# A change to a kernel

A Trainium2 kernel in Tile for eight cores. Each change is traced through the code before it is run; then its result is given, and at the end why.

## The inputs

From the reference program:

~~~python
D_MODEL = 1024
BATCH = 1
SEQ = 1024
DEPTH = 1
HEAD_DIM = 64
DIL_GROUPS = ((128, 1), (512, 4), (2048, 16))
N_GROUPS = 3
HEADS_PER_GROUP = 4
N_ATTN_HEADS = N_GROUPS * HEADS_PER_GROUP
ATTN_W = N_ATTN_HEADS * HEAD_DIM
ATTN_OUT_W = HEADS_PER_GROUP * HEAD_DIM
BLK = 128
SGU_CHUNK = 128
SGU_GROUPS = 4
SGU_W = 512
SGU_GROUP_W = SGU_W // SGU_GROUPS
N_BRANCH = 2
IN_W = 3 * ATTN_W + 2 * SGU_W + N_BRANCH * D_MODEL
MEM_LEN = 256
MEM_HEADS = 4
MEM_HEAD_DIM = 128
MEM_W = MEM_HEADS * MEM_HEAD_DIM
D_FF = -(-8 * D_MODEL // (3 * 256)) * 256
EPS = 1e-6
kernel_name = "hybrid_dilated_attn_sgu_gated_block"
_drawn_inputs = setup_float32
def setup_float32(seed: int = 0) -> dict:
    key = jax.random.key(0)
    ks = jax.random.split(key, 24)
    f32 = jnp.float32
    def nrm(k, shape, scale):
        return jax.random.normal(k, shape, f32) * scale
    def gain(k, shape):
        return 1.0 + 0.02 * jax.random.normal(k, shape, f32)
    L = DEPTH
    return {
        "x": nrm(ks[0], (BATCH, SEQ, D_MODEL), 1.0),
        "mem": nrm(ks[1], (BATCH, MEM_LEN, D_MODEL), 1.0),
        "g_mix": gain(ks[2], (L, D_MODEL)),
        "w_in": nrm(ks[3], (L, D_MODEL, IN_W), D_MODEL ** -0.5),
        "b_gate": nrm(ks[4], (L, N_BRANCH * D_MODEL), 0.1),
        "w_sgu_spatial": nrm(ks[5], (L, SGU_GROUPS, SGU_CHUNK, SGU_CHUNK), 0.5 * SGU_CHUNK ** -0.5),
        "b_sgu_spatial": 1.0 + nrm(ks[6], (L, SGU_GROUPS, SGU_CHUNK), 0.1),
        "g_sgu": gain(ks[7], (L, SGU_W)),
        "w_branch_attn": nrm(ks[8], (L, ATTN_OUT_W, D_MODEL), ATTN_OUT_W ** -0.5),
        "w_branch_sgu": nrm(ks[9], (L, SGU_W, D_MODEL), SGU_W ** -0.5),
        "w_out": nrm(ks[10], (L, D_MODEL, D_MODEL), D_MODEL ** -0.5),
        "g_cross": gain(ks[11], (L, D_MODEL)),
        "g_mem": gain(ks[12], (L, D_MODEL)),
        "w_q_cross": nrm(ks[13], (L, D_MODEL, MEM_W), D_MODEL ** -0.5),
        "w_kv_cross": nrm(ks[14], (L, D_MODEL, 2 * MEM_W), D_MODEL ** -0.5),
        "w_o_cross": nrm(ks[15], (L, MEM_W, D_MODEL), MEM_W ** -0.5),
        "g_ffn": gain(ks[16], (L, D_MODEL)),
        "w_gate_up": nrm(ks[17], (L, D_MODEL, 2 * D_FF), D_MODEL ** -0.5),
        "w_down": nrm(ks[18], (L, D_FF, D_MODEL), D_FF ** -0.5),
        "g_final": gain(ks[19], (D_MODEL,)),
    }
def setup_float32(seed=0):
    import zlib
    import numpy as np
    out = dict(_drawn_inputs(seed))
    spreads = {}
    factors = {'g_mix': 5.16,
     'b_gate': 3.449,
     'g_sgu': 8.0,
     'g_cross': 8.0,
     'g_mem': 8.0,
     'g_ffn': 11.137,
     'g_final': 8.031}
    for name, (base, spread) in spreads.items():
        noise = np.random.default_rng([zlib.crc32(name.encode()), seed]).standard_normal(out[name].shape)
        drawn = base * np.exp(spread * noise) if base else spread * noise
        out[name] = __import__('jax').numpy.asarray(drawn.astype(out[name].dtype))
    for name, factor in factors.items():
        out[name] = (out[name] * factor).astype(out[name].dtype)
    return out
def setup_inputs():
    return {k: jnp.asarray(v).astype(jnp.bfloat16) for k, v in setup_float32(0).items()}
~~~

## The kernel

This version passes the check below. Parts that the changes do not touch are left out, as marked.

~~~python
import math
import numpy as np
import ml_dtypes
import concourse.bass as bass
from concourse import mybir
from concourse.libnrt import PhysicalAddress
from concourse.replica_groups import logical_to_physical_core_id
from concourse.kernels.custom_comms.operand import get_peer_info
BF = mybir.dt.bfloat16
H = mybir.dt.float16
F32 = mybir.dt.float32
ACT = mybir.ActivationFunctionType
ALU = mybir.AluOpType
AX = mybir.AxisListType
G8 = [list(range(8))]
DIL = (1, 4, 16)
WIN = (128, 512, 2048)
EPS = 1e-6
NEG = -1e30
BLK = [(2, 3), (2, 2), (1, 2), (0, -1), (1, 1), (2, 1), (0, 0), (0, 1), (1, 0), (2, 0)]
FIRST = {0: 6, 1: 3, 2: 1, 3: 0}
def _slopes():
    def pow2(n):
        start = 2.0 ** (-8.0 / n)
        return [start ** (i + 1) for i in range(n)]
    s = pow2(8) + pow2(16)[0::2][:4]
    return np.array(sorted(s, reverse=True), dtype=np.float32).reshape(3, 4)
def _bias_table():
    sl = _slopes()
    out = np.zeros((8, 128, 10, 128), np.float32)
    i = np.arange(128)
    for core in range(8):
        p, h = core // 4, core % 4
        tq = 2 * i + p
        for b, (g, dlt) in enumerate(BLK):
            if g == 0 and dlt == -1:
                own = 2 * np.arange(64) + p
                oth = 2 * np.arange(64) + (1 - p)
                tk = np.concatenate([own, oth]) - 128
            elif g == 0:
                tk = 2 * i + (p if dlt == 0 else 1 - p)
            else:
                tk = 2 * i + p - 256 * dlt
            d = tq[:, None] - tk[None, :]
            ok = (d >= 0) & (d % DIL[g] == 0) & (d // DIL[g] <= WIN[g] // DIL[g])
            out[core, :, b, :] = np.where(ok, -sl[g, h] * d, NEG)
    return out
def _tril_mask():
    sp = np.concatenate([2 * np.arange(64) + 1, 2 * np.arange(64)])
    tp = np.concatenate([2 * np.arange(64), 2 * np.arange(64) + 1])
    return (tp[None, :] >= sp[:, None]).astype(np.float32)
def _phys(logical, node):
    return PhysicalAddress.from_phys(logical_to_physical_core_id(logical, node), node_id=node)
def input_shard_spec():
    return {"w_kv_cross": (None, None, ("core_a", "core_b", "hbm"))}
def kernel(tc, ins, outs):
    nc = tc.nc
    cst = np.zeros((128, 384), np.float32)
    cst[:, 0:128] = np.eye(128)
    cst[:, 128:256] = _tril_mask()
    cst[:, 256:384] = 1.0 / 128
    cst_d = nc.inline_tensor(cst.astype(np.float16), name="cst")
    bias_d = nc.inline_tensor(_bias_table().reshape(8, 128, 1280), name="biastab")
    ncd = nc.allow_non_contiguous_dma(reason="small vectors and permuted rows")
    ET = mybir.EngineType
    with ncd, tc.manual_schedule(engines={ET.PE, ET.Activation, ET.DVE, ET.SP}), tc.sbuf_pool(name="keep", bufs=1) as kp, tc.sbuf_pool(name="slots", bufs=1) as sp, \
            tc.psum_pool(name="psum", bufs=1) as ps:
        def slot(i, shape, name, dt=BF):
            return sp.tile(shape, dt, name=name, tag=f"s{i}", bufs=1)
        ident = kp.tile([128, 384], H, name="ident")
        eyeb = kp.tile([128, 128], BF, name="eyeb")
        gv = kp.tile([24, 128], BF, name="gv")
        gT = kp.tile([128, 24], F32, name="gT")
        bgh = kp.tile([128, 2], F32, name="bgh")
        bgl = kp.tile([128, 2], BF, name="bgl")
        gfb = kp.tile([128, 1024], BF, name="gfb")
        xo = kp.tile([128, 1024], BF, name="xo")
        xT = kp.tile([128, 8, 128], BF, name="xT")
        wba = kp.tile([128, 2, 1024], BF, name="wba")
        gr = kp.tile([128, 8, 2, 128], H, name="gr")
        uvr = kp.tile([128, 8, 128], H, name="uvr")
        yr = kp.tile([64, 8, 64], H, name="yr")
        kva = kp.tile([128, 8, 256], H, name="kva")
        mB = kp.tile([128, 8, 128], H, name="mB")
        kvs = kp.tile([128, 256], H, name="kvs")
        yT = kp.tile([64, 512], H, name="yT")
        y2 = kp.tile([128, 2, 128], H, name="y2")
        mA = kp.tile([128, 8, 128], H, name="mA")
        mg = kp.tile([128, 8, 128], H, name="mg")
        st = kp.tile([128, 64], F32, name="st")
        dum = kp.tile([128, 2], F32, name="dum")
        xs = [slot(i, [128, 4, 1024], f"xs{i}") for i in range(2)]
        aT = [slot(4 + i, [128, 8, 512], f"aT{i}", H) for i in range(2)]
        wbs = slot(6, [128, 4, 1024], "wbs")
        wout = [slot(7 + i, [128, 8, 512], f"wout{i}") for i in range(2)]
        wq = slot(9, [128, 8, 512], "wq")
        mem = kp.tile([128, 2, 1024], BF, name="mem")
        nc.sync.dma_start(out=ident[:], in_=cst_d[:, :])
        nc.sync.dma_start(out=mem[:], in_=ins["mem"][0].rearrange("(t p) d -> p t d", p=128))
        nhalf = kp.tile([128, 8], F32, name="nhalf")
        nc.gpsimd.memset(nhalf[:], -0.5)
        ones = kp.tile([128, 128], F32, name="ones")
        ones1 = kp.tile([1, 128], BF, name="ones1")
        nc.gpsimd.memset(ones1[:], 1.0)
        gfr = kp.tile([1, 1024], BF, name="gfr")
        onesh = kp.tile([128, 2], H, name="onesh")
# ... lines 107 to 110 left out
        def rsqrt(dst, ms, w=1):
            nc.gpsimd.tensor_scalar(out=dst, in0=ms, scalar1=EPS, scalar2=None, op0=ALU.add)
            nc.gpsimd.tensor_tensor(out=dst, in0=dst, in1=nhalf[:, 0:w], op=ALU.pow)
        with tc.sbuf_pool(name="pa", bufs=1) as pa, tc.sbuf_pool(name="pw", bufs=2) as pw:
            w1 = pa.tile([128, 8, 576], BF, name="w1")
            wuv = pa.tile([128, 8, 128], BF, name="wuv")
            wgl = pa.tile([128, 8, 256], BF, name="wgl")
            wkv = pa.tile([128, 8, 128], BF, name="wkv")
            gmv = pa.tile([128, 8], BF, name="gmv")
            gm = pa.tile([128, 8], F32, name="gm")
            mT = pa.tile([128, 8, 256], BF, name="mT")
            wkvg = pa.tile([128, 8, 128], H, name="wkvg")
            bias = pa.tile([128, 10, 128], F32, name="bias")
            qA = pa.tile([128, 512], H, name="qA")
            qC = pa.tile([128, 512], H, name="qC")
            kp0 = pa.tile([128, 1024], H, name="kp0")
            kp1 = pa.tile([128, 512], H, name="kp1")
            kp2 = pa.tile([128, 512], H, name="kp2")
            v0 = pa.tile([128, 12, 128], H, name="v0")
            v12 = pa.tile([128, 4, 2, 128], H, name="v12")
            uvs = pa.tile([128, 8, 128], H, name="uvs")
            gts = pa.tile([128, 8, 2, 128], H, name="gts")
            junk = pa.tile([128, 1024], BF, name="junk")
            junk2 = pa.tile([128, 1024], BF, name="junk2")
            rB = pa.tile([128, 512], F32, name="rB")
            gsb = pa.tile([128, 512], BF, name="gsb")
            bsb = pa.tile([1, 4, 128], BF, name="bsb")
            wsn = pa.tile([128, 4, 128], BF, name="wsn")
            wsp = pa.tile([128, 4, 128], BF, name="wsp")
            wsT = pa.tile([128, 4, 128], H, name="wsT")
            vn = pa.tile([128, 4, 128], H, name="vn")
            wsR = pa.tile([128, 4, 128], H, name="wsR")
            ys = pa.tile([128, 4, 128], H, name="ys")
            pid = nc.sync.partition_id()
            par = pid // 4
            hd = pid % 4
            xv = ins["x"][0].rearrange("(t i p) d -> i t p d", p=2, i=128)
            wi = ins["w_in"][0].rearrange("(k p) n -> p k n", p=128)
            def load_x(half):
                sel = par if half == 0 else 1 - par
                for t in range(4):
                    nc.sync.dma_start(out=xs[half][:, t, :],
                                      in_=xv[:, t, bass.ds(sel, 1), :].rearrange("i o d -> i (o d)"))
            wig = ins["w_in"][0][:, 0:2304].rearrange("(k p) (z h n) -> p k z h n", p=128, h=4, n=64)
            def load_w1(dst, zs, ks=slice(0, 8)):
                for i, z in enumerate(zs):
                    nc.sync.dma_start(out=w1[:, ks, dst + 64 * i:dst + 64 * i + 64],
                                      in_=wig[:, ks, z, bass.ds(hd, 1), :].rearrange("p k o n -> p k (o n)"))
            def load(dst, name):
                nc.sync.dma_start(out=dst, in_=ins[name][0].rearrange("(k p) n -> p k n", p=128))
            for i, n in enumerate(("g_mix", "g_cross", "g_ffn")):
                nc.scalar.dma_start(out=gv[8 * i:8 * i + 8, :], in_=ins[n][0].rearrange("(k p) -> k p", p=128))
            load_x(0)
            nc.scalar.dma_start(out=gfr[:], in_=ins["g_final"][:].unsqueeze(0))
            load_w1(0, (0, 1), slice(0, 4))
            load_w1(0, (0, 1), slice(4, 8))
            load_w1(128, (2, 5, 4, 3))
            load_x(1)
            nc.sync.dma_start(out=wuv[:], in_=wi[:, :, bass.ds(pid * 128 + 2304, 128)])
            load_w1(384, (6, 7, 8))
            nc.sync.dma_start(out=gmv[:], in_=ins["g_mem"][0].rearrange("(p k) -> p k", p=128))
            nc.sync.dma_start(out=bgl[:], in_=ins["b_gate"][0, bass.ds(pid * 256, 256)].rearrange("(k p) -> p k", p=128))
            nc.sync.dma_start(out=wkv[:], in_=ins["w_kv_cross"][0].rearrange("(p k) n -> p k n", p=128))
            nc.sync.dma_start(out=bias[:], in_=bias_d[bass.ds(pid, 1), :, :].rearrange("o p (b f) -> p (o b) f", b=10))
            nc.sync.dma_start(out=wgl[:], in_=wi[:, :, bass.ds(pid * 256 + 3328, 256)])
            wsv = ins["w_sgu_spatial"][0].rearrange("g (i p) s -> p i g s", p=2)
            for p in range(2):
                nc.sync.dma_start(out=wsn[64 * p:64 * p + 64, :, :], in_=wsv[p])
            nc.sync.dma_start(out=bsb[:].rearrange("p a b -> p (a b)"), in_=ins["b_sgu_spatial"][0].rearrange("g t -> (g t)").unsqueeze(0))
            nc.sync.dma_start(out=gsb[:], in_=ins["g_sgu"][0].unsqueeze(0).to_broadcast([128, 512]))
            load(wbs[:], "w_branch_sgu")
            load(wba[:], "w_branch_attn")
            xc = ins["x"][0].rearrange("(c i p) d -> i c p d", p=2, i=64)
            for p in range(2):
                nc.sync.dma_start(out=xo[64 * p:64 * p + 64, :],
                                  in_=xc[:, bass.ds(pid, 1), p, :].rearrange("i o d -> i (o d)"))
            nc.vector.memset(junk2[:], 0.0)
            wps = ps.tile([128, 512], F32, name="mm", tag="w", bufs=4)
            for _ in range(8):
                nc.tensor.matmul(wps[:], lhsT=junk2[:, 0:128], rhs=junk2[:, 0:512], start=True, stop=True)
            nc.vector.tensor_copy(eyeb[:], ident[:, 0:128])
            def vectors():
                gps = ps.tile([128, 24], BF, name="gps", tag="w", bufs=4)
                nc.tensor.transpose(gps[:], gv[:], eyeb[0:24, 0:24])
                nc.vector.tensor_copy(gT[:], gps[:])
# ... lines 196 to 200 left out
            def stats_x(half):
                for t in range(4 - half):
                    c = 4 * half + t
                    nc.scalar.activation(out=junk[:], in_=xs[half][:, t, :], func=ACT.Square, scale=1.0 / 32, accum_out=st[:, c:c + 1])
            xn = slot(2, [128, 4, 1024], "xn", H)
            def norm_x():
                rsqrt(st[:, 12:16], st[:, 4:8], 4)
                for t in range(4):
                    nc.vector.tensor_scalar(out=xn[:, t, :], in0=xs[1][:, t, :], scalar1=st[:, 12 + t:13 + t], scalar2=None, op0=ALU.mult)
            xt2 = {}
            def trans_x(half):
                dt = H if half else BF
                big = ps.tile([128, 6, 512], dt, name="xt", tag="q4", bufs=1)
                small = xt2[0] if half == 0 else ps.tile([128, 2, 512], dt, name="xt2", tag="w", bufs=4)
                xsrc, eye = (xn, ident[:, 0:128]) if half else (xs[0], eyeb[:])
                for t in range(4):
                    if half == 0 and t == 2:
                        vectors()
                    for k in range(8):
                        dst = big[:, k] if k < 6 else small[:, k - 6]
                        nc.tensor.transpose(dst[:, t * 128:(t + 1) * 128], xsrc[:, t, k * 128:(k + 1) * 128], eye)
                for k in range(8):
                    dst = aT[half][:, k, :]
                    if k < 6:
                        nc.vector.tensor_scalar(out=dst, in0=big[:, k], scalar1=gT[:, k:k + 1], scalar2=None, op0=ALU.mult)
                    else:
                        nc.scalar.activation(out=dst, in_=small[:, k - 6], func=ACT.Copy, scale=gT[:, k:k + 1])
            def bcast_r():
                rsqrt(st[:, 8:12], st[:, 0:4], 4)
                diag = pw.tile([128, 512], F32, name="tmp")
                nc.vector.tensor_tensor(out=diag[:].rearrange("p (a b) -> p a b", a=4), in0=ident[:, 0:128].unsqueeze(1).to_broadcast([128, 4, 128]),
                                        in1=st[:, 8:12].unsqueeze(2).to_broadcast([128, 4, 128]), op=ALU.mult)
                o = ps.tile([128, 512], F32, name="mm", tag="w", bufs=4)
                nc.tensor.matmul(o[:], lhsT=ones[:], rhs=diag[:], start=True, stop=True)
                nc.scalar.copy(rB[:], o[:])
            def mulr(dst, o, p0, p1, scale=1.0):
                nc.vector.scalar_tensor_tensor(out=dst, in0=o[p0:p1, :], scalar=scale, in1=rB[p0:p1, :], op0=ALU.mult, op1=ALU.mult)
            def mmT(w, c0, half):
                o = ps.tile([128, 512], F32, name="mm", tag="w", bufs=4)
                for k in range(8):
                    nc.tensor.matmul(o[:], lhsT=w[:, k, c0:c0 + 128], rhs=aT[half][:, k, :], start=(k == 0), stop=(k == 7))
                return o
            def uv(half):
                o = mmT(wuv, 0, half)
                tmp = o
                if half == 0:
                    tmp = pw.tile([128, 512], F32, name="tmp")
                    mulr(tmp[:], o, 0, 128)
                nc.scalar.activation(out=uvs[:, :, half * 64:(half + 1) * 64], in_=tmp[:].rearrange("p (s f) -> p s f", s=8), func=ACT.Gelu_apprx_tanh)
            def own_v(t2):
                o = ps.tile([128, 2, 192], F32, name="mm", tag="w", bufs=4)
                for t in range(2):
                    for k in range(8):
                        nc.tensor.matmul(o[:, t, :], lhsT=aT[0][:, k, (2 * t2 + t) * 128:(2 * t2 + t + 1) * 128], rhs=w1[:, k, 384:576],
                                         start=(k == 0), stop=(k == 7))
                for t in range(2):
                    tt = 2 * t2 + t
                    r = st[:, 8 + tt:9 + tt]
                    for d, a, rr in ((v12[:, tt, :, 0:64], o[:, t, 64:192].rearrange("p (a b) -> p a b", a=2), r), (v0[:, tt, 0:64], o[:, t, 0:64], r),
                                     (v0[0:64, 8 + tt, 0:64], o[64:128, t, 0:64], r[64:128])):
                        if t2 == 0:
                            nc.vector.tensor_scalar(out=d, in0=a, scalar1=rr, scalar2=None, op0=ALU.mult)
                        else:
                            nc.scalar.activation(out=d, in_=a, func=ACT.Copy, scale=rr)
            def mem_stats():
                for t in range(2):
                    nc.scalar.activation(out=junk[:], in_=mem[:, t, :], func=ACT.Square, scale=1.0 / 32, accum_out=st[:, 16 + t:17 + t])
                rsqrt(st[:, 18:20], st[:, 16:18], 2)
            def mem_weights():
                nc.gpsimd.tensor_copy(gm[:], gmv[:])
                for k in range(8):
                    nc.vector.tensor_scalar(out=wkvg[:, k, :], in0=wkv[:, k, :], scalar1=gm[:, k:k + 1], scalar2=None, op0=ALU.mult)
            def mem_trans():
                for k4 in range(2):
                    tp = ps.tile([128, 4, 256], BF, name="mm", tag="w", bufs=4)
                    if k4 == 0:
                        xt2[0] = ps.tile([128, 2, 512], BF, name="xt2", tag="w", bufs=4)
                    for k in range(4):
                        for t in range(2):
                            nc.tensor.transpose(tp[:, k, t * 128:(t + 1) * 128], mem[:, t, 4 * k4 + k::8], eyeb[:])
                    nc.vector.tensor_copy(mT[:, 4 * k4:4 * k4 + 4, :], tp[:])
            def mem_kv():
                o = ps.tile([128, 2, 128], F32, name="mm", tag="w", bufs=4)
                for t in range(2):
                    for k in range(8):
                        nc.tensor.matmul(o[:, t, :], lhsT=mT[:, k, t * 128:(t + 1) * 128], rhs=wkvg[:, k, :], start=(k == 0), stop=(k == 7))
                for t in range(2):
                    nc.scalar.activation(out=kvs[:, t * 128:(t + 1) * 128], in_=o[:, t, :], func=ACT.Copy, scale=st[:, 18 + t:19 + t])
                with tc.collective(replica_groups=G8, shared_outs=[kva[:]], sems=1, stream="kv") as cc:
                    (recv,) = cc.sems
                    inc = cc.remote_dma_broadcast_einops(kva[:], kvs[:], remote_sem=recv, repeat="R p f -> S p R f")
                    cc.wait_inc(recv, inc, acquire=[kva[:]])
            mem_trans()
            for n in range(2):
                o = ps.tile([128, 512], F32, name="gfp", tag="w", bufs=4)
# ... lines 296 to 305 left out
            nc.vector.tensor_tensor_reduce(out=junk2[:], in0=xs[1][:, 3, :], in1=xs[1][:, 3, :], scale=1.0 / 1024, scalar=0.0,
                                           op0=ALU.mult, op1=ALU.add, accum_out=st[:, 7:8])
            stats_x(1)
            o = mmT(w1, 256, 0)
# ... lines 310 to 312 left out
            mem_stats()
            uv(0)
            own_v(0)
            trans_x(1)
            own_v(1)
            mem_weights()
            uv(1)
            nc.scalar.copy(wout[0][0:1, 0, 0:2], dum[0:1, 0:2])
            nc.scalar.activation(out=dum[:, 1:2], in_=dum[:, 0:1], func=ACT.Exp)
            with tc.collective(replica_groups=G8, shared_outs=[uvr[:]], sems=1, stream="uv") as cc:
                (recv,) = cc.sems
                inc = cc.remote_dma_broadcast_einops(uvr[:], uvs[:], remote_sem=recv, rearrange="R p S f -> S p R f")
                cc.wait_inc(recv, inc, acquire=[uvr[:]])
            o = mmT(w1, 320, 1)
            nc.scalar.copy(kp0[0:64, 512:1024], o[0:64, :])
            vT = pw.tile([128, 512], H, name="tmp")
            nc.scalar.copy(vT[64:128, :], o[64:128, :])
            mem_kv()
            o = ps.tile([128, 4, 64], H, name="mm", tag="w", bufs=4)
            for t in range(4):
                nc.tensor.transpose(o[:, t, :], vT[64:128, t * 128:(t + 1) * 128], ident[64:128, 64:128])
            nc.vector.tensor_copy(v0[:, 4:8, 0:64], o[:])
            nc.vector.tensor_copy(v0[64:128, 8:12, 0:64], o[64:128])
            Ps, PTs = {}, {}
            def scores(*js):
                big = ps.tile([128, 16, 128], F32, name="sc", tag="q4", bufs=1)
                scs = [big[:, 6:16] if j == 0 else big[:, 0:10] for j in js]
                for j, sc in zip(js, scs):
                    scores_mm(j, sc)
                for j, sc in zip(js, scs):
                    soft(j, sc)
            def scores_mm(j, sc):
                f = FIRST[j]
                for b in range(f, 10):
                    g, dl = BLK[b]
                    if g == 0:
                        c = 2 * j - 1
                        if dl == -1:
                            rhs = kp0[:].rearrange("p (q n) -> p q n", q=2)[:, :, c * 64:(c + 1) * 64]
                        else:
                            rhs = kp0[:, dl * 512 + j * 128:dl * 512 + (j + 1) * 128]
                        lhs = qA
                    elif g == 1:
                        rhs, lhs = kp1[:, (j - dl) * 128:(j - dl + 1) * 128], qA
                    else:
                        rhs, lhs = kp2[:, (j - dl) * 128:(j - dl + 1) * 128], qC
                    nc.tensor.matmul(sc[:, b, :], lhsT=lhs[:, j * 128:(j + 1) * 128], rhs=rhs, start=True, stop=True)
            def soft(j, sc):
                f = FIRST[j]
                S = pw.tile([128, 10, 128], F32, name="S")
                nc.vector.tensor_tensor_reduce(out=S[:, f:, :], in0=sc[:, f:, :], in1=bias[:, f:, :], scale=-1.0, scalar=3e38,
                                               op0=ALU.add, op1=ALU.min, accum_out=st[:, 20 + j:21 + j])
                P = pw.tile([128, 10, 128], H, name="P", bufs=4)
                nc.scalar.activation(out=P[:, f:, :], in_=S[:, f:, :], func=ACT.Exp, bias=st[:, 20 + j:21 + j], scale=-1.0,
                                     accum_out=st[:, 24 + j:25 + j])
                Ps[j] = P
            def normP(j):
                f = FIRST[j]
                nc.vector.reciprocal(st[:, 28 + j:29 + j], st[:, 24 + j:25 + j])
                nc.vector.tensor_scalar(out=Ps[j][:, f:, :], in0=Ps[j][:, f:, :], scalar1=st[:, 28 + j:29 + j], scalar2=None, op0=ALU.mult)
            def transP(j):
                f = FIRST[j]
                PT = pw.tile([128, 10, 128], H, name="PT")
                for lo, hi in ((f, 5), (max(5, f), 10)):
                    if hi <= lo:
                        continue
                    tp = ps.tile([128, 5, 128], H, name="tp", tag="w", bufs=4)
                    for b in range(lo, hi):
                        nc.tensor.transpose(tp[:, b - lo, :], Ps[j][:, b, :], ident[:, 0:128])
                    if lo < 5 or j == 0:
                        nc.vector.tensor_copy(PT[:, lo:hi, :], tp[:, 0:hi - lo, :])
                    else:
                        nc.scalar.copy(PT[:, lo:hi, :], tp[:, 0:hi - lo, :])
                PTs[j] = PT
            def pv(j):
                f = FIRST[j]
                yp = ps.tile([128, 128], F32, name="mm", tag="w", bufs=4)
                for b in range(f, 10):
                    g, dl = BLK[b]
                    if g == 0:
                        lhs = v0[:, (7 if dl == -1 else 4 * dl) + j, :]
                    elif g == 1:
                        lhs = v12[:, j - dl, 0, :]
                    else:
                        lhs = v12[:, j - dl, 1, :]
                    nc.tensor.matmul(yp[:], lhsT=lhs, rhs=PTs[j][:, b, :], start=(b == f), stop=(b == 9))
                nc.vector.tensor_copy(yT[:, j * 128:(j + 1) * 128], yp[0:64, :])
            def gate_mm(m, half):
                return mmT(wgl, m * 128, half)
            def gate_ev(o, m, half):
                tmp = o
                if half == 0:
                    tmp = pw.tile([128, 512], F32, name="tmp")
                    mulr(tmp[:], o, 0, 128)
                nc.scalar.activation(out=gts[:, :, m, half * 64:(half + 1) * 64], in_=tmp[:].rearrange("p (s f) -> p s f", s=8),
                                     func=ACT.Tanh, bias=bgh[:, m:m + 1], scale=0.5)
            def gate(m, half):
                gate_ev(gate_mm(m, half), m, half)
            def send_gates():
                with tc.collective(replica_groups=G8, shared_outs=[gr[:]], sems=1, stream="gate") as cc:
                    (recv,) = cc.sems
                    inc = cc.remote_dma_broadcast_einops(gr[:].rearrange("p r m f -> p r (m f)"), gts[:].rearrange("p r m f -> p r (m f)"),
                                                         remote_sem=recv, rearrange="R p S f -> S p R f")
                    cc.wait_inc(recv, inc, acquire=[gr[:]])
            def spatial_w():
                tp = ps.tile([128, 4, 128], BF, name="mm", tag="w", bufs=4)
                for g in range(4):
                    nc.tensor.transpose(tp[:, g, :], wsp[:, g, :], eyeb[:])
                nc.vector.tensor_tensor(out=wsT[:], in0=tp[:], in1=ident[:, 128:256].unsqueeze(1).to_broadcast([128, 4, 128]), op=ALU.mult)
# ... lines 422 to 428 left out
            def sgu_norm():
                vp = ps.tile([128, 4, 128], H, name="mm", tag="w", bufs=4)
                for g in range(4):
                    nc.tensor.transpose(vp[:, g, :], uvr[:, 4 + g, :], ident[:, 0:128])
                nc.scalar.activation(out=junk[:, 0:512], in_=vp[:].rearrange("p a b -> p (a b)"), func=ACT.Square, scale=512 ** -0.5, accum_out=st[:, 32:33])
                vps_.append(vp)
                rsqrt(st[:, 33:34], st[:, 32:33])
            vps_ = []
            def sgu_v():
                vp = vps_[0]
                nc.vector.tensor_tensor(out=vn[:].rearrange("p a b -> p (a b)"), in0=vp[:].rearrange("p a b -> p (a b)"), in1=gsb[:], op=ALU.mult)
            def sgu_scale():
                nc.vector.tensor_scalar(out=wsR[:], in0=wsT[:], scalar1=st[:, 33:34], scalar2=None, op0=ALU.mult)
            def sgu_mix():
                mix = ps.tile([128, 512], F32, name="mm", tag="w", bufs=4)
                nc.tensor.matmul(mix[:], lhsT=ones1[:], rhs=gfr[:, 0:512], start=True, stop=False)
                for g in range(4):
                    nc.tensor.matmul(mix[:, g * 128:(g + 1) * 128], lhsT=vn[:, g, :], rhs=wsR[:, g, :], start=False, stop=(g == 3))
                mixs.append(mix)
            mixs = []
            def sgu_out():
                nc.vector.tensor_tensor(out=ys[:].rearrange("p a b -> p (a b)"), in0=mixs[0][:], in1=uvr[:, 0:4, :].rearrange("p a b -> p (a b)"), op=ALU.mult)
            def branch_b(hf):
                o = ps.tile([128, 4, 128], F32, name="mm", tag="w", bufs=4)
                for m in range(4):
                    for kk in range(4):
                        nc.tensor.matmul(o[:, m, :], lhsT=wbs[:, kk, (hf * 4 + m) * 128:(hf * 4 + m + 1) * 128], rhs=ys[:, kk, :], start=(kk == 0), stop=(kk == 3))
                return o
            def branch_b_ev(o, hf):
                for p in range(2):
                    nc.vector.scalar_tensor_tensor(out=mB[:, hf * 4:hf * 4 + 4, p * 64:(p + 1) * 64],
                                                   in0=g1[:, hf * 4:hf * 4 + 4, (1 - p) * 64:(2 - p) * 64], scalar=1.0,
                                                   in1=o[:, :, p * 64:(p + 1) * 64], op0=ALU.add, op1=ALU.mult)
            wov = ins["w_out"][0].rearrange("(k p) n -> p k n", p=128)
            for n in range(2):
                nc.sync.dma_start(out=wout[n][:], in_=wov[:, :, n * 512:(n + 1) * 512])
            load(wq[:], "w_q_cross")
            wo = slot(0, [128, 4, 1024], "wo")
            load(wo[:], "w_o_cross")
            scores(3)
            spatial_w()
            nc.vector.tensor_scalar(out=bgh[:], in0=bgl[:], scalar1=0.5, scalar2=None, op0=ALU.mult)
            gate(0, 0)
            normP(3)
            sgu_norm()
            scores(2)
            sgu_v()
            gate(0, 1)
            transP(3)
            normP(2)
            scores(1, 0)
            w_early = [slot(2 + i, [128, 8, 2, 256], f"gu{i}") for i in range(2)]
            nc.vector.memset(w_early[0][0:1, 0:1, 0:1, 0:1], 0.0)
            gate(1, 0)
            sgu_scale()
            pv(3)
            transP(2)
            sgu_mix()
            normP(1)
            normP(0)
            sgu_out()
            wqs = slot(1, [128, 8, 512], "wqs", H)
            def scale_q(ks):
                for k in ks:
                    nc.vector.tensor_scalar(out=wqs[:, k, :], in0=wq[:, k, :], scalar1=gT[:, 8 + k:9 + k], scalar2=None, op0=ALU.mult)
            scale_q(range(2))
            o = gate_mm(1, 1)
            gate_ev(o, 1, 1)
            send_gates()
            transP(1)
            transP(0)
            pv(2)
            pv(1)
            pv(0)
            with tc.collective(replica_groups=G8, shared_outs=[yr[:]], sems=1, stream="y") as cc:
                (recv,) = cc.sems
                inc = cc.remote_dma_broadcast_einops(yr[:], yT[:].rearrange("p (s f) -> p s f", s=8), remote_sem=recv,
                                                     rearrange="R p S f -> S p R f")
                cc.wait_inc(recv, inc, acquire=[yr[:]])
            nc.vector.memset(w_early[0][0:1, 0:1, 1:2, 0:1], 0.0)
            scale_q(range(2, 5))
            bps = [branch_b(0)]
            tp = ps.tile([128, 8, 128], BF, name="xop", tag="w", bufs=4)
            for j in range(8):
                nc.tensor.transpose(tp[:, j, :], xo[:, j * 128:(j + 1) * 128], eyeb[:])
            for hh in range(2):
                eng = nc.scalar.copy if hh else nc.vector.tensor_copy
                eng(y2[64 * hh:64 * hh + 64, :, :].rearrange("d a (p f) -> d a p f", p=2),
                    yr[:].rearrange("d (p a b) f -> d b a p f", p=2, b=2)[:, hh])
            nc.scalar.copy(xT[:], tp[:])
            for hf in range(2):
                if hf:
                    bps.append(branch_b(1))
                branch_b_ev(bps[hf], hf)
                o = ps.tile([128, 4, 128], F32, name="mm", tag="w", bufs=4)
                for m in range(4):
                    for kk in range(2):
                        nc.tensor.matmul(o[:, m, :], lhsT=wba[:, kk, (hf * 4 + m) * 128:(hf * 4 + m + 1) * 128], rhs=y2[:, kk, :], start=(kk == 0), stop=(kk == 1))
                sl = slice(hf * 4, hf * 4 + 4)
                nc.vector.scalar_tensor_tensor(out=mA[:, sl, :], in0=g0[:, sl, :], scalar=1.0, in1=o[:], op0=ALU.add, op1=ALU.mult)
                nc.vector.tensor_tensor(out=mg[:, sl, :], in0=mA[:, sl, :], in1=mB[:, sl, :], op=ALU.add)
            scale_q(range(5, 8))
            vps = ps.tile([128, 4, 256], H, name="vps", tag="w", bufs=4)
            for h in range(4):
                for m2 in range(2):
                    nc.tensor.transpose(vps[:, h, m2 * 128:(m2 + 1) * 128], kva[:, h, m2 * 128:(m2 + 1) * 128], ident[:, 0:128])
        wgu = ins["w_gate_up"][0].rearrange("(k p) n -> p k n", p=128)
        wdv = ins["w_down"][0].rearrange("(k p) n -> p k n", p=128)
        gu, dn = [], []
        def load_gu(c, w):
            for z in range(2):
                nc.sync.dma_start(out=w[:, :, z, :], in_=wgu[:, :, z * 2816 + c * 256:z * 2816 + (c + 1) * 256])
            gu.append(w)
        for c, sl in enumerate((2, 3, 4, 5, 9, 6, 7, 8, 1, 0)):
            w = w_early[c] if c < 2 else slot(sl, [128, 8, 2, 256], f"gu{c}")
            load_gu(c, w)
        with tc.sbuf_pool(name="pb", bufs=1) as pb, tc.sbuf_pool(name="pf", bufs=3) as pf:
            def bank(name):
                return ps.tile([128, 512], F32, name=name, tag="w", bufs=4)
            load_gu(10, pb.tile([128, 8, 2, 256], BF, name="gu10"))
            for c in range(2):
                dn.append(pb.tile([128, 4, 1024], BF, name=f"dn{c}"))
            for c, sl in enumerate((2, 3, 4, 5)):
                dn.append(slot(sl, [128, 4, 1024], f"dn{c + 2}"))
            for c in range(6):
                n = 4 if c < 5 else 2
                nc.sync.dma_start(out=dn[c][:, 0:n, :], in_=wdv[:, 4 * c:4 * c + n, :])
            wt = []
            def warm(n):
                if not wt:
                    wt.append(ps.tile([128, 384], F32, name="q4", tag="q4", bufs=1))
                for _ in range(n):
                    nc.tensor.matmul(wt[0][:], lhsT=ident[:, 0:128], rhs=ident[:], start=True, stop=True)
            Km = pb.tile([128, 4, 256], H, name="Km")
            junk = pb.tile([128, 1024], BF, name="junkb")
            cT = pb.tile([128, 8, 128], H, name="cT")
            cq = pb.tile([128, 8, 128], H, name="cq")
            for n in range(2):
                if n == 0:
                    o = ps.tile([128, 4, 512], F32, name="q4", tag="q4", bufs=1)[:, :, 0:128]
                    order = [(k, m) for q in range(2) for m in range(4) for k in range(4 * q, 4 * q + 4)]
                else:
                    order = [(k, m) for m in range(4) for k in range(8)]
                    os = [ps.tile([128, 2, 128], F32, name="h1p", tag="w", bufs=4) for _ in range(2)]
                for k, m in order:
                    nc.tensor.matmul(os[m // 2][:, m % 2, :] if n else o[:, m, :], lhsT=wout[n][:, k, m * 128:(m + 1) * 128], rhs=mg[:, k, :], start=(k == 0), stop=(k == 7))
                if n == 0:
                    nc.vector.scalar_tensor_tensor(out=cT[:, 0:4, :], in0=o[:], scalar=0.5, in1=xT[:, 0:4, :], op0=ALU.mult, op1=ALU.add)
                    nc.scalar.activation(out=cq[:, 0:4, :], in_=cT[:, 0:4, :], func=ACT.Square, scale=1.0 / 32)
                    nc.scalar.copy(Km[:], vps[:])
                else:
                    for z in range(2):
                        ks = slice(4 + 2 * z, 6 + 2 * z)
                        nc.vector.scalar_tensor_tensor(out=cT[:, ks, :], in0=os[z][:], scalar=0.5, in1=xT[:, ks, :], op0=ALU.mult, op1=ALU.add)
                        nc.scalar.activation(out=cq[:, ks, :], in_=cT[:, ks, :], func=ACT.Square, scale=1.0 / 32)
            qT = pb.tile([128, 4, 128], H, name="qT")
            Pc = pb.tile([128, 4, 256], H, name="Pc")
            PcT = pb.tile([128, 4, 2, 128], H, name="PcT")
            oT = pb.tile([128, 4, 128], H, name="oT")
            def mem_pv(h, copy=nc.vector.tensor_copy):
                o = ps.tile([128, 128], F32, name="op", tag="w", bufs=4)
                for m2 in range(2):
                    nc.tensor.matmul(o[:], lhsT=kva[:, 4 + h, m2 * 128:(m2 + 1) * 128], rhs=PcT[:, h, m2, :], start=(m2 == 0), stop=(m2 == 1))
                copy(oT[:, h, :], o[:])
            q2 = ps.tile([128, 128], F32, name="q4", tag="q4", bufs=1)
            q0, q1, q3, ms_ = (ps.tile([128, 128], F32, name="q13", tag="w", bufs=4) for _ in range(4))
            qps = [q0[:], q1[:], q2[:], q3[:]]
            ms = ms_[:, 0:1]
            def q_mm(ks, h):
                for k in ks:
                    nc.tensor.matmul(qps[h], lhsT=wqs[:, k, h * 128:(h + 1) * 128], rhs=cT[:, k, :], start=(k == 0), stop=(k == 7))
            def ms_mm(ks):
                for k in ks:
                    nc.tensor.matmul(ms, lhsT=cq[:, k, :], rhs=onesh[:, 0:1], start=(k == 0), stop=(k == 7))
            q_mm(range(4), 0)
# ... lines 604 to 606 left out
            def q_copy(h):
                if h % 2:
                    nc.scalar.copy(qT[:, h, :], qps[h])
                else:
                    nc.vector.tensor_copy(qT[:, h, :], qps[h])
            def mem_sc(h):
                o = ps.tile([128, 256], F32, name="scp", tag="w", bufs=4)
                nc.tensor.matmul(o[:], lhsT=qT[:, h, :], rhs=Km[:, h, :], start=True, stop=True)
                scs.append(o)
            def mem_max(h):
                nc.vector.tensor_reduce(out=st[:, 40 + h:41 + h], in_=scs[h][:], axis=AX.X, op=ALU.max)
                nc.vector.tensor_scalar(out=st[:, 44 + h:45 + h], in0=st[:, 40 + h:41 + h], scalar1=st[:, 36:37], scalar2=-1.0,
                                        op0=ALU.mult, op1=ALU.mult)
            q_mm(range(4, 8), 0)
            q_copy(0)
            ms_mm(range(4, 8))
            nc.vector.tensor_scalar(out=st[:, 34:35], in0=ms, scalar1=EPS, scalar2=128.0, op0=ALU.add, op1=ALU.mult)
            nc.gpsimd.tensor_tensor(out=st[:, 36:37], in0=st[:, 34:35], in1=nhalf[:, 0:1], op=ALU.pow)
            q_mm(range(4, 8), 1)
# ... lines 626 to 628 left out
            q_copy(2)
            mem_sc(1)
            q_mm(range(8), 3)
            q_copy(3)
            mem_sc(2)
            mem_sc(3)
            warm(10)
            tps = {}
            def mem_exp(h):
                nc.scalar.activation(out=Pc[:, h, :], in_=scs[h][:], func=ACT.Exp, bias=st[:, 44 + h:45 + h], scale=st[:, 36:37],
                                     accum_out=st[:, 48 + h:49 + h])
            def mem_rec(h):
                nc.vector.reciprocal(st[:, 52 + h:53 + h], st[:, 48 + h:49 + h])
            def mem_norm_p(h):
                nc.vector.tensor_scalar(out=Pc[:, h, :], in0=Pc[:, h, :], scalar1=st[:, 52 + h:53 + h], scalar2=None, op0=ALU.mult)
            def mem_tr(h):
                tps[h] = ps.tile([128, 2, 128], H, name="tpx", tag="w", bufs=4)
                for m2 in range(2):
                    nc.tensor.transpose(tps[h][:, m2, :], Pc[:, h, m2 * 128:(m2 + 1) * 128], ident[:, 0:128])
            def mem_copy(h, copy=nc.vector.tensor_copy):
                copy(PcT[:, h], tps[h][:])
# ... lines 650 to 658 left out
            mem_copy(0)
            warm(1)
            mem_tr(1)
            mem_norm_p(2)
# ... lines 663 to 673 left out
            h2T = pb.tile([128, 8, 128], H, name="h2T")
            fT = pb.tile([128, 8, 128], H, name="fT")
            for n in range(2):
                if n == 0:
                    o = ps.tile([128, 4, 512], F32, name="q4", tag="q4", bufs=1)[:, :, 0:128]
                    order = [(h, m) for h in range(4) for m in range(4)]
                else:
                    o = ps.tile([128, 4, 128], F32, name="h2p", tag="w", bufs=4)
                    order = [(h, m) for m in range(4) for h in range(4)]
                for i, (h, m) in enumerate(order):
                    if n == 0 and i == 4:
                        mem_pv(3)
                    nc.tensor.matmul(o[:, m, :], lhsT=wo[:, h, (4 * n + m) * 128:(4 * n + m + 1) * 128], rhs=oT[:, h, :], start=(h == 0), stop=(h == 3))
# ... lines 687 to 699 left out
            hq = pb.tile([128, 8, 128], H, name="hq")
            rb2 = pb.tile([128, 128], F32, name="rb2")
            dr = pb.tile([128, 128], F32, name="dr")
            def h2_rows():
                for n in range(2):
                    nc.scalar.activation(out=hq[:, 4 * n:4 * n + 4, :], in_=h2T[:, 4 * n:4 * n + 4, :], func=ACT.Square, scale=1.0 / 32)
                o = ps.tile([128, 1], F32, name="ms2", tag="w", bufs=4)
                for k in range(8):
                    nc.tensor.matmul(o[:], lhsT=hq[:, k, :], rhs=onesh[:, 0:1], start=(k == 0), stop=(k == 7))
                nc.vector.tensor_scalar(out=st[:, 56:57], in0=o[:], scalar1=EPS, scalar2=None, op0=ALU.add)
                nc.gpsimd.tensor_tensor(out=st[:, 58:59], in0=st[:, 56:57], in1=nhalf[:, 0:1], op=ALU.pow)
                nc.vector.tensor_scalar(out=dr[:], in0=ident[:, 0:128], scalar1=st[:, 58:59], scalar2=None, op0=ALU.mult)
            def h2_norm():
                o = ps.tile([128, 128], F32, name="rbp", tag="w", bufs=4)
                nc.tensor.matmul(o[:], lhsT=ones[:], rhs=dr[:], start=True, stop=True)
                nc.vector.tensor_copy(rb2[:], o[:])
            hid = pb.tile([128, 22, 128], H, name="hid")
            gups = {}
            def gate_up(c):
                if c == 0:
                    o = ps.tile([128, 4, 512], F32, name="q4", tag="q4", bufs=1)[:, :, 0:128]
                    order = [(k, i) for k in range(8) for i in range(4)]
                else:
                    o = ps.tile([128, 4, 128], F32, name="gup", tag="w", bufs=4)
                    order = [(k, i) for i in range(4) for k in range(8)]
                for k, i in order:
                    nc.tensor.matmul(o[:, i, :], lhsT=gu[c][:, k, i // 2, (i % 2) * 128:(i % 2) * 128 + 128], rhs=fT[:, k, :], start=(k == 0), stop=(k == 7))
                gups[c] = o
            def hidden(c):
                t = pf.tile([128, 4, 128], F32, name="gun")
                nc.vector.tensor_tensor(out=t[:], in0=gups[c][:], in1=rb2[:].unsqueeze(1).to_broadcast([128, 4, 128]), op=ALU.mult)
                sg = pf.tile([128, 2, 128], F32, name="sg")
                nc.scalar.activation(out=sg[:], in_=t[:, 0:2], func=ACT.Silu)
                nc.vector.tensor_tensor(out=hid[:, 2 * c:2 * c + 2, :], in0=t[:, 2:4], in1=sg[:], op=ALU.mult)
# ... lines 734 to 743 left out
            h3g = pb.tile([128, 1024], H, name="h3g")
            of = pb.tile([128, 1024], BF, name="of")
            every = pb.tile([128, 8, 1024], BF, name="every")
            cols = (slice(0, 512), slice(512, 768), slice(768, 1024))
            op = [ps.tile([128, c.stop - c.start], F32, name="h3p", tag="w", bufs=4) for c in cols]
            nc.scalar.activation(out=dum[:, 1:2], in_=dum[:, 0:1], func=ACT.Sqrt)
            def down(n, ks):
                for k in ks:
                    nc.tensor.matmul(op[n][:], lhsT=hid[:, k, :], rhs=dn[k // 4][:, k % 4, cols[n]], start=(k == 0), stop=(k == 21))
# ... lines 753 to 795 left out
~~~

## The check

Each version is built for the chip and then run in the instruction-level simulator with its race detector on. The run must end, and the outputs must be finite and agree with the reference within bounds. A version can fail by a data race, a semaphore race, a deadlock, NaN or inf, wrong values, a read of memory that it has not written, or a refusal by the build. The simulator fills memory that was never written with NaN and refuses most reads of bytes that still belong to an earlier tile. Tile gives a tile its slot at its first write; tiles of one tag take their slots in the order in which the code first writes them, while other ready work may be reordered; a deadlock over slots is found when the kernel is built. The race detector takes semaphore waits and drains, with what follows from them, as order. Queue order serves between TensorE's matmuls and transposes, except in the row-tile case below; on another engine it does not order a compute instruction's write after an earlier compute instruction's read, whatever the distance. It also counts as data races, when nothing orders them, two engines on one PSUM bank and 32-partition quadrant, reads included; two matmuls from different row tiles of one tiling mode into one bank and quadrant; and two Pool instructions in which different Q7 cores both read or both write the same 16 partitions, the cores being counted from each operand's start partition. A wait on an engine's compute instruction covers its earlier compute instructions. Most reads of SBUF or PSUM bytes last written under another tensor's name are refused, padding included.

## Change 1, to the kernel above

~~~diff
--- before.py
+++ after.py
@@ -25,12 +25,10 @@
         return [start ** (i + 1) for i in range(n)]
     s = pow2(8) + pow2(16)[0::2][:4]
     return np.array(sorted(s, reverse=True), dtype=np.float32).reshape(3, 4)
-def _bias_table():
-    sl = _slopes()
-    out = np.zeros((8, 128, 10, 128), np.float32)
+def _distance_table():
+    out = np.zeros((2, 128, 10, 128), np.float16)
     i = np.arange(128)
-    for core in range(8):
-        p, h = core // 4, core % 4
+    for p in range(2):
         tq = 2 * i + p
         for b, (g, dlt) in enumerate(BLK):
             if g == 0 and dlt == -1:
@@ -43,7 +41,7 @@
                 tk = 2 * i + p - 256 * dlt
             d = tq[:, None] - tk[None, :]
             ok = (d >= 0) & (d % DIL[g] == 0) & (d // DIL[g] <= WIN[g] // DIL[g])
-            out[core, :, b, :] = np.where(ok, -sl[g, h] * d, NEG)
+            out[p, :, b, :] = np.where(ok, d, 60000.0)
     return out
 def _tril_mask():
     sp = np.concatenate([2 * np.arange(64) + 1, 2 * np.arange(64)])
@@ -55,19 +53,19 @@
     return {"w_kv_cross": (None, None, ("core_a", "core_b", "hbm"))}
 def kernel(tc, ins, outs):
     nc = tc.nc
-    cst = np.zeros((128, 384), np.float32)
+    cst = np.zeros((128, 256), np.float32)
     cst[:, 0:128] = np.eye(128)
     cst[:, 128:256] = _tril_mask()
-    cst[:, 256:384] = 1.0 / 128
     cst_d = nc.inline_tensor(cst.astype(np.float16), name="cst")
-    bias_d = nc.inline_tensor(_bias_table().reshape(8, 128, 1280), name="biastab")
+    dist_d = nc.inline_tensor(_distance_table().reshape(2, 128, 1280), name="disttab")
+    slope_d = nc.inline_tensor(np.ascontiguousarray(np.broadcast_to(-_slopes().T[:, None, :], (4, 128, 3))), name="slopetab")
     ncd = nc.allow_non_contiguous_dma(reason="small vectors and permuted rows")
     ET = mybir.EngineType
     with ncd, tc.manual_schedule(engines={ET.PE, ET.Activation, ET.DVE, ET.SP}), tc.sbuf_pool(name="keep", bufs=1) as kp, tc.sbuf_pool(name="slots", bufs=1) as sp, \
             tc.psum_pool(name="psum", bufs=1) as ps:
         def slot(i, shape, name, dt=BF):
             return sp.tile(shape, dt, name=name, tag=f"s{i}", bufs=1)
-        ident = kp.tile([128, 384], H, name="ident")
+        ident = kp.tile([128, 256], H, name="ident")
         eyeb = kp.tile([128, 128], BF, name="eyeb")
         gv = kp.tile([24, 128], BF, name="gv")
         gT = kp.tile([128, 24], F32, name="gT")
@@ -92,7 +90,9 @@
         xs = [slot(i, [128, 4, 1024], f"xs{i}") for i in range(2)]
         aT = [slot(4 + i, [128, 8, 512], f"aT{i}", H) for i in range(2)]
         wbs = slot(6, [128, 4, 1024], "wbs")
-        wout = [slot(7 + i, [128, 8, 512], f"wout{i}") for i in range(2)]
+        wout = [slot(7, [128, 8, 512], "wout0")]
+        dist = slot(8, [128, 10, 128], "dist", H)
+        slope = kp.tile([128, 3], F32, name="slope")
         wq = slot(9, [128, 8, 512], "wq")
         mem = kp.tile([128, 2, 1024], BF, name="mem")
         nc.sync.dma_start(out=ident[:], in_=cst_d[:, :])
@@ -171,7 +171,8 @@
             nc.sync.dma_start(out=gmv[:], in_=ins["g_mem"][0].rearrange("(p k) -> p k", p=128))
             nc.sync.dma_start(out=bgl[:], in_=ins["b_gate"][0, bass.ds(pid * 256, 256)].rearrange("(k p) -> p k", p=128))
             nc.sync.dma_start(out=wkv[:], in_=ins["w_kv_cross"][0].rearrange("(p k) n -> p k n", p=128))
-            nc.sync.dma_start(out=bias[:], in_=bias_d[bass.ds(pid, 1), :, :].rearrange("o p (b f) -> p (o b) f", b=10))
+            nc.sync.dma_start(out=dist[:], in_=dist_d[bass.ds(par, 1), :, :].rearrange("o p (b f) -> p (o b) f", b=10))
+            nc.sync.dma_start(out=slope[:], in_=slope_d[bass.ds(hd, 1), :, :].rearrange("o p g -> (o p) g"))
             nc.sync.dma_start(out=wgl[:], in_=wi[:, :, bass.ds(pid * 256 + 3328, 256)])
             wsv = ins["w_sgu_spatial"][0].rearrange("g (i p) s -> p i g s", p=2)
             for p in range(2):
@@ -316,6 +317,15 @@
             trans_x(1)
             own_v(1)
             mem_weights()
+            nc.vector.tensor_scalar(out=bias[:], in0=dist[:], scalar1=30000.0, scalar2=NEG, op0=ALU.is_ge, op1=ALU.mult)
+            for b, (g, _) in enumerate(BLK):
+                b0 = b
+                while b0 and BLK[b0 - 1][0] == g:
+                    b0 -= 1
+                if b == 9 or BLK[b + 1][0] != g:
+                    nc.vector.scalar_tensor_tensor(out=bias[:, b0:b + 1, :], in0=dist[:, b0:b + 1, :], scalar=slope[:, g:g + 1], in1=bias[:, b0:b + 1, :],
+                                                   op0=ALU.mult, op1=ALU.add)
+            wout.append(slot(8, [128, 8, 512], "wout1"))
             uv(1)
             nc.scalar.copy(wout[0][0:1, 0, 0:2], dum[0:1, 0:2])
             nc.scalar.activation(out=dum[:, 1:2], in_=dum[:, 0:1], func=ACT.Exp)
@@ -478,7 +488,7 @@
             normP(2)
             scores(1, 0)
             w_early = [slot(2 + i, [128, 8, 2, 256], f"gu{i}") for i in range(2)]
-            nc.vector.memset(w_early[0][0:1, 0:1, 0:1, 0:1], 0.0)
+            nc.vector.memset(w_early[0][0:1, 0:1, 0:2, 0:1], 0.0)
             gate(1, 0)
             sgu_scale()
             pv(3)
@@ -496,6 +506,7 @@
             gate_ev(o, 1, 1)
             send_gates()
             transP(1)
+            nc.vector.memset(w_early[0][0:1, 2:3, 1:2, 0:1], 0.0)
             transP(0)
             pv(2)
             pv(1)
@@ -505,7 +516,7 @@
                 inc = cc.remote_dma_broadcast_einops(yr[:], yT[:].rearrange("p (s f) -> p s f", s=8), remote_sem=recv,
                                                      rearrange="R p S f -> S p R f")
                 cc.wait_inc(recv, inc, acquire=[yr[:]])
-            nc.vector.memset(w_early[0][0:1, 0:1, 1:2, 0:1], 0.0)
+            nc.vector.memset(w_early[0][0:1, 4:5, 1:2, 0:1], 0.0)
             scale_q(range(2, 5))
             bps = [branch_b(0)]
             tp = ps.tile([128, 8, 128], BF, name="xop", tag="w", bufs=4)
@@ -536,8 +547,8 @@
         wdv = ins["w_down"][0].rearrange("(k p) n -> p k n", p=128)
         gu, dn = [], []
         def load_gu(c, w):
-            for z in range(2):
-                nc.sync.dma_start(out=w[:, :, z, :], in_=wgu[:, :, z * 2816 + c * 256:z * 2816 + (c + 1) * 256])
+            for z, ks in ((0, slice(0, 8)), (1, slice(0, 2)), (1, slice(2, 4)), (1, slice(4, 8))) if c == 0 else ((0, slice(0, 8)), (1, slice(0, 8))):
+                nc.sync.dma_start(out=w[:, ks, z, :], in_=wgu[:, ks, z * 2816 + c * 256:z * 2816 + (c + 1) * 256])
             gu.append(w)
         for c, sl in enumerate((2, 3, 4, 5, 9, 6, 7, 8, 1, 0)):
             w = w_early[c] if c < 2 else slot(sl, [128, 8, 2, 256], f"gu{c}")
@@ -556,7 +567,7 @@
             wt = []
             def warm(n):
                 if not wt:
-                    wt.append(ps.tile([128, 384], F32, name="q4", tag="q4", bufs=1))
+                    wt.append(ps.tile([128, 256], F32, name="q4", tag="q4", bufs=1))
                 for _ in range(n):
                     nc.tensor.matmul(wt[0][:], lhsT=ident[:, 0:128], rhs=ident[:], start=True, stop=True)
             Km = pb.tile([128, 4, 256], H, name="Km")
@@ -632,7 +643,7 @@
             q_copy(3)
             mem_sc(2)
             mem_sc(3)
-            warm(10)
+            warm(15)
             tps = {}
             def mem_exp(h):
                 nc.scalar.activation(out=Pc[:, h, :], in_=scs[h][:], func=ACT.Exp, bias=st[:, 44 + h:45 + h], scale=st[:, 36:37],
~~~

### Trace

1. Diff in order.
 - `_distance_table` replaces `_bias_table`: fp16 (2,128,10,128), entry d where allowed and 60000.0 elsewhere.
 - `cst` and `ident` go from 384 to 256 columns.
 - `dist_d` (2,128,1280) fp16 and `slope_d` (4,128,3) fp32 replace `bias_d`.
 - `wout` holds only slot 7 at first. `dist` [128,10,128] fp16 takes tag s8, and `slope` [128,3] fp32 joins the keep pool.
 - Two SP loads replace the bias load.
 - After `mem_weights()`, one DVE `tensor_scalar` and several `scalar_tensor_tensor` build `bias`, then `wout1` is appended on tag s8.
 - The first `w_early[0]` memset widens to `0:2`, a memset at `[0:1, 2:3, 1:2, 0:1]` comes after `transP(1)`, and the last one moves to `4:5`.
 - `load_gu` for c=0 cuts z=1 into k 0:2, 2:4 and 4:8.
 - `warm` uses 256 columns, and `warm(10)` becomes `warm(15)`.

2. Does fp16 hold the table exactly? The largest allowed distance is in block (2,3): tk = 2i+p-768, so d ≤ 254+768 = 1022. Integers up to 2048 are exact in fp16. 60000 is 32·1875, also exact, and below the fp16 maximum 65504. The masked entries, where d may be negative or not a multiple, are all replaced by 60000.

3. Are slope rows indexed as before? The old value was `-sl[g, h] * d` with p = core // 4, h = core % 4. `-_slopes().T` has shape (4,3), indexed [h, g]; broadcast over 128 partitions it is (4,128,3). `slope_d[bass.ds(hd, 1)]` with hd = pid % 4 picks h, and `slope[:, g:g + 1]` picks g. `dist_d[bass.ds(par, 1)]` with par = pid // 4 picks p. In `(o p) g` the o dim has size 1 and stride 384 = 128·3, so it merges; the destination is [128,3]. In `p (o b) f` the shape is [128,10,128], equal to `dist`. Same selection as before.

4. Loop over BLK, group numbers 2,2,1,0,1,2,0,0,1,2. At b=0 the next group is also 2, so nothing is issued. At b=1 the next is 1; b0 walks to 0, covering 0:2. b=2 covers 2:3, b=3 covers 3:4, b=4 covers 4:5 and b=5 covers 5:6. b=6 issues nothing; at b=7, b0=6, covering 6:8. b=8 covers 8:9. At b=9 the short-circuit `b == 9` prevents indexing BLK[10]; it covers 9:10. Every block is touched exactly once, with its own g.

5. Arithmetic. The `tensor_scalar` gives (dist ≥ 30000)·(-1e30): -1e30 when masked, a signed zero otherwise. Then dist·slope + bias gives -sl·d when allowed and -1e30 minus at most tens of thousands when masked, which rounds to -1e30 in fp32. No infinity and no 0·inf appears. `soft` then reads what it read before.

6. Are these operands legal on VectorE? All are in SBUF; fp16 and fp32 inputs with fp32 output are converted inside. The scalars are fp32 immediates or one [128,1] fp32 pointer, which the Trainium skill's vector page allows. All inputs start at partition 0, so the different-quadrant hang condition is not met. In-place `in1=bias` and `out=bias` use the identical pattern, with no shifted overlap, and a two-tensor op has no 2-port split.

7. Is the DVE-to-DVE chain ordered? The same page warns that DRAIN does not make a same-engine read-after-write safe. Here the write and read of `bias` both go through tile accesses, for which the framework draws dependencies and emits waits. The first reader is `soft(3)`, later on DVE. `bias` is first written whole by the `tensor_scalar`, covering all ten blocks before any partial one.

8. Slot 8: dist (2560 B), then wout1 (8192 B), then gu7 (c=7 has sl 8). First writes: the dist DMA, then `dma_start(out=wout[n][:]` with n=1, then load_gu(7), all on SP in code order. The tag stays sized at 8192 B. wout1 must wait for the last dist reader, the b=9 `scalar_tensor_tensor`. Could SP wait there on a DVE op that itself needs a later SP load? DVE work up to that point needs xs, w1, wkv, gmv, dist and slope, all issued earlier on SP, and gv on the scalar queue. No cycle. wout1 is written in full by its DMA before `lhsT=wout[n][:, k, ...]`, so no old-name bytes are read.

9. Python order: `wout.append` runs before the loop over `wout[n]`. Printed uses before it touch only `wout[0]`, and that one is after the append. Left-out lines before the append cannot be checked for `wout[1]`; none is assumed.

10. `ident` at 256: printed readers use 0:128, 128:256, 64:128 on partitions 64:128, and `ident[:]` in `warm`. Its output `wt[0][:]` is [128,256] fp32, 1 KiB, within one bank and matching rhs. The removed 1/128 columns had no other printed reader; left-out lines cannot be seen. The longer warm burst stays on PE writing its own q4 tile, before the next q4 tile; TensorE queue order covers PE against PE, and the tile's release covers others.

11. `w_early[0]` pieces. Memset 1 touches k=0 for z=0 and 1; memset 2 k=2, z=1; memset 3 k=4, z=1. DMA z=0 and DMA z=1 0:2 overlap memset 1; 2:4 overlaps memset 2; 4:8 overlaps memset 3. Each is a tracked write-after-write, so zeros land first and are overwritten. The pieces 0:2, 2:4, 4:8 cover k 0..7 without gap, so `gu[0][:, k, ...]` reads loaded weights.

12. Could the new memset close a wait cycle? It sits on DVE between `transP(1)` and `transP(0)`, and the slot was already taken from `xn` by memset 1. It needs nothing later on DVE or SP. SP stops at 2:4 and then 4:8 until those memsets; memset 3 has the position it had. The `yr` exchange before it uses yT, not a gu load. It closes.

13. Space: ident loses 256 B per partition, slope adds a few bytes, and `bias` remains; s8 is unchanged. No growth.

14. Weighing: no fault followed from any printed line. The riskiest access is wout1's DMA over dist's bytes in slot 8; the release after the last `scalar_tensor_tensor` orders it, and the full wout1 load closes the name check. What remains uncertain is the left-out lines that might name `wout[1]` or `ident` beyond column 256. The forecast is that it passes.

Verdict before the run: it passes the check (chance of passing: 88 in 100).

### Result

The version passed the check.

## Why change 1 passed

A near version produced NaN or inf:

~~~text
concourse.bass_interp.WorkerFailure: Worker process crashed during simulation: 1 (exit code 1), 2 (exit code 1), 3 (exit code 1), 4 (exit code 1), 5 (exit code 1), 6 (exit code 1), 7 (exit code 1), 8 (exit code 1)
Worker 1 raised bass_rust.NonfiniteError: disttab has 123584 nonfinite elements, 75.4296875%
(The other workers' errors are in this exception's `raised`, and on stderr.)
~~~

From that version to this one:

~~~diff
--- before.py
+++ after.py
@@ -42,5 +42,5 @@
             d = tq[:, None] - tk[None, :]
             ok = (d >= 0) & (d % DIL[g] == 0) & (d // DIL[g] <= WIN[g] // DIL[g])
-            out[p, :, b, :] = np.where(ok, d, np.inf)
+            out[p, :, b, :] = np.where(ok, d, 60000.0)
     return out
 def _tril_mask():
@@ -318,4 +318,5 @@
             own_v(1)
             mem_weights()
+            nc.vector.tensor_scalar(out=bias[:], in0=dist[:], scalar1=30000.0, scalar2=NEG, op0=ALU.is_ge, op1=ALU.mult)
             for b, (g, _) in enumerate(BLK):
                 b0 = b
@@ -323,5 +324,6 @@
                     b0 -= 1
                 if b == 9 or BLK[b + 1][0] != g:
-                    nc.vector.tensor_scalar(out=bias[:, b0:b + 1, :], in0=dist[:, b0:b + 1, :], scalar1=slope[:, g:g + 1], scalar2=NEG, op0=ALU.mult, op1=ALU.max)
+                    nc.vector.scalar_tensor_tensor(out=bias[:, b0:b + 1, :], in0=dist[:, b0:b + 1, :], scalar=slope[:, g:g + 1], in1=bias[:, b0:b + 1, :],
+                                                   op0=ALU.mult, op1=ALU.add)
             wout.append(slot(8, [128, 8, 512], "wout1"))
             uv(1)
~~~

The easiest break is the mask value in the fp16 table. `np.where(ok, d, 60000.0)` keeps every loaded element finite, and 60000 is below fp16's maximum of 65504. The `tensor_scalar` (`op0=ALU.is_ge`, 30000.0, then times `NEG`) turns it into -1e30. Allowed distances are at most 1022, so they stay below 30000 and are exact in fp16. The `scalar_tensor_tensor` then adds dist times the negative slope. With the largest slope, about 0.71, a masked entry moves by roughly 42,400, which -1e30 in fp32 absorbs.

The near version stored `np.inf` and clipped with `op1=ALU.max` against `NEG`. On paper that ends finite (a negative slope times inf is -inf, and the max gives -1e30), but the message names `disttab`, not `bias`: 123584 of 163840 elements (75.4296875%). 163840 is 128·1280, the one parity slice that a core reads. Likely it stopped at that load, before any VectorE arithmetic. The deciding rule, that a nonfinite value met in the run is refused, comes from the message and the check, not from a skill page. How a chip treats the infinite table is not run.

The slot-8 handover from `dist` to `wout1` is kept by the slot release and by the DMA that writes the whole of `wout1`.

The trace in hindsight. The forecast was right. Steps 2, 4 and 5 decided it: finite sentinel, each block scaled once with its own group, -1e30 surviving the addition. Recounts agree: 2560 B for `dist`, 8192 B for `wout1` and `gu7`, k pieces covering 0 to 7.

Step 7 is loose: "The first reader is `soft(3)`"; the eight `scalar_tensor_tensor` instructions read `bias` as `in1` before that, and the tracked dependencies that the step names order them too. Step 9 holds: the one printed use before the loop over `wout[n]`, the `nc.scalar.copy` into `wout[0]`, comes after `wout.append`.

Step 8's list of loads, "xs, w1, wkv, gmv, dist and slope", omits `wuv`, `mem` and `ident`, also issued earlier on SP, so its conclusion stands.

Steps 9 and 10 rested on left-out lines for `wout[1]` and the removed `ident` columns; the pass settles both for the simulator, and the slot-8 and memset wait-cycle doubts too.

To carry over. When a mask table is replaced by a compact one, check that its sentinel is finite in the table's own dtype, lies clear of every valid value, and becomes the mask value before any scaling. A later clip does not excuse an infinity in the loaded data under this check.
